# Transposed-activation path: the DRAM bounce is replaced by block transposes on the vector engine straight into `spread`

A Trainium2 kernel in raw Bass, reviewed for correctness before it was run.

## The reference

~~~python
import jax, jax.numpy as jnp
from jax import lax
import numpy as np
D_MODEL = 2048
BATCH = 1
SEQ = 256
DEPTH = 2
CHUNK = 64
RMS_EPS = 1e-6
A_HEAD_DIM = 64
A_HEADS = (D_MODEL // 2) // A_HEAD_DIM
A_KV_HEADS = A_HEADS // 4
A_Q_PER_KV = A_HEADS // A_KV_HEADS
A_WIDTH = A_HEADS * A_HEAD_DIM
A_KV_WIDTH = A_KV_HEADS * A_HEAD_DIM
WINDOW = 128
WIN_CHUNKS = WINDOW // CHUNK
BAND = WIN_CHUNKS * CHUNK
GMLP_BLOCK = 128
B_GROUP_DIM = 128
B_GROUPS = (D_MODEL // 2) // B_GROUP_DIM
B_WIDTH = B_GROUPS * B_GROUP_DIM
HYB_IN_WIDTH = A_WIDTH + 2 * A_KV_WIDTH + 2 * B_WIDTH
HYB_MIX_WIDTH = A_WIDTH + B_WIDTH
C_HEAD_DIM = 128
C_HEADS = D_MODEL // C_HEAD_DIM
C_WIDTH = C_HEADS * C_HEAD_DIM
SB_QBLOCK = 128
FFN_HIDDEN = ((8 * D_MODEL // 3 + 255) // 256) * 256
N_EVEN = (DEPTH + 1) // 2
N_ODD = DEPTH // 2
kernel_name = "hybrid_swa_gmlp_stickbreaking_encoder"
def rms_norm(x, w):
    xf = x.astype(jnp.float32)
    y = xf * lax.rsqrt(jnp.mean(xf * xf, axis=-1, keepdims=True) + RMS_EPS)
    return (y * w.astype(jnp.float32)).astype(x.dtype)
def alibi_slopes(n_heads):
    return jnp.asarray(2.0 ** (-8.0 * np.arange(1, n_heads + 1) / n_heads), dtype=jnp.float32)
def sliding_window_sink_attention(q, k, v, q_norm_w, k_norm_w, sinks):
    b, s = q.shape[0], q.shape[1]
    nc = s // CHUNK
    qf = rms_norm(q, q_norm_w).astype(jnp.float32) * (A_HEAD_DIM ** -0.5)
    kf = rms_norm(k, k_norm_w).astype(jnp.float32)
    vf = v.astype(jnp.float32)
    qc = qf.reshape(b, nc, CHUNK, A_KV_HEADS, A_Q_PER_KV, A_HEAD_DIM)
    def band(t):
        tc = t.reshape(b, nc, CHUNK, A_KV_HEADS, A_HEAD_DIM)
        tp = jnp.pad(tc, ((0, 0), (WIN_CHUNKS - 1, 0), (0, 0), (0, 0), (0, 0)))
        return jnp.concatenate([tp[:, o:o + nc] for o in range(WIN_CHUNKS)], axis=2)
    kb, vb = band(kf), band(vf)
    logits = jnp.einsum('bnqhgd,bnkhd->bnhgqk', qc, kb)
    qi = jnp.arange(CHUNK)
    ki = jnp.arange(BAND)
    dist = jnp.abs(qi[:, None] - ki[None, :] + (WIN_CHUNKS - 1) * CHUNK).astype(jnp.float32)
    slopes = alibi_slopes(A_HEADS).reshape(A_KV_HEADS, A_Q_PER_KV, 1, 1)
    key_pos = (jnp.arange(nc)[:, None] - (WIN_CHUNKS - 1)) * CHUNK + ki[None, :]
    valid = (key_pos >= 0)[:, None, None, None, :]
    logits = jnp.where(valid, logits - slopes * dist, -jnp.inf)
    sink = sinks.astype(jnp.float32).reshape(A_KV_HEADS, A_Q_PER_KV, 1, 1)
    m = jnp.maximum(jnp.max(logits, axis=-1, keepdims=True), sink)
    p = jnp.exp(logits - m)
    probs = p / (jnp.sum(p, axis=-1, keepdims=True) + jnp.exp(sink - m))
    o = jnp.einsum('bnhgqk,bnkhd->bnqhgd', probs, vb)
    return o.reshape(b, s, A_WIDTH)
def spatial_gating(u, g, gate_norm_w, w_spatial, b_spatial):
    b, s = u.shape[0], u.shape[1]
    nb = s // GMLP_BLOCK
    u = jax.nn.gelu(u).reshape(b, nb, GMLP_BLOCK, B_GROUPS, B_GROUP_DIM)
    g = rms_norm(jax.nn.gelu(g).reshape(b, s, B_GROUPS, B_GROUP_DIM), gate_norm_w)
    g = g.reshape(b, nb, GMLP_BLOCK, B_GROUPS, B_GROUP_DIM)
    idx = jnp.arange(GMLP_BLOCK) // CHUNK
    chunk_causal = idx[None, :] <= idx[:, None]
    ws = jnp.where(chunk_causal[None], w_spatial, 0.0).astype(g.dtype)
    gate = jnp.einsum('gij,bnjgc->bnigc', ws, g) + b_spatial.T.astype(g.dtype)[:, :, None]
    return (u * gate).reshape(b, s, B_WIDTH)
def stick_breaking_attention(q, k, v):
    b, s = q.shape[0], q.shape[1]
    qf = q.astype(jnp.float32) * (C_HEAD_DIM ** -0.5)
    kf = k.astype(jnp.float32)
    vf = v.astype(jnp.float32)
    outs = []
    for i in range(s // SB_QBLOCK):
        q0, q1 = i * SB_QBLOCK, (i + 1) * SB_QBLOCK
        z = jnp.einsum('bqhd,bkhd->bhqk', qf[:, q0:q1], kf[:, :q1])
        mask = (q0 + jnp.arange(SB_QBLOCK))[:, None] > jnp.arange(q1)[None, :]
        log_beta = jax.nn.log_sigmoid(z)
        log_keep = jnp.where(mask, jax.nn.log_sigmoid(-z), 0.0)
        later = lax.cumsum(log_keep, axis=3, reverse=True) - log_keep
        w = jnp.where(mask, jnp.exp(log_beta + later), 0.0)
        outs.append(jnp.einsum('bhqk,bkhd->bqhd', w, vf[:, :q1]))
    return jnp.concatenate(outs, axis=1).reshape(b, s, C_WIDTH)
def swiglu(h, w_gate, w_up, w_down):
    return (jax.nn.silu(h @ w_gate) * (h @ w_up)) @ w_down
def setup_inputs(seed: int = 0) -> dict:
    key = jax.random.key(seed)
    ks = jax.random.split(key, 20)
    nrm = lambda k, shape, scale: jax.random.normal(k, shape, jnp.float32) * scale
    return {
        "x": nrm(ks[0], (BATCH, SEQ, D_MODEL), 1.0),
        "mixer_norm_w": 1.0 + nrm(ks[1], (DEPTH, D_MODEL), 0.02),
        "ffn_norm_w": 1.0 + nrm(ks[2], (DEPTH, D_MODEL), 0.02),
        "w_ffn_gate": nrm(ks[3], (DEPTH, D_MODEL, FFN_HIDDEN), D_MODEL ** -0.5),
        "w_ffn_up": nrm(ks[4], (DEPTH, D_MODEL, FFN_HIDDEN), D_MODEL ** -0.5),
        "w_ffn_down": nrm(ks[5], (DEPTH, FFN_HIDDEN, D_MODEL), FFN_HIDDEN ** -0.5),
        "hyb_w_in": nrm(ks[6], (N_EVEN, D_MODEL, HYB_IN_WIDTH), D_MODEL ** -0.5),
        "hyb_q_norm_w": 1.0 + nrm(ks[7], (N_EVEN, A_HEAD_DIM), 0.02),
        "hyb_k_norm_w": 1.0 + nrm(ks[8], (N_EVEN, A_HEAD_DIM), 0.02),
        "hyb_sinks": nrm(ks[9], (N_EVEN, A_HEADS), 0.5),
        "hyb_gate_norm_w": 1.0 + nrm(ks[10], (N_EVEN, B_GROUPS, B_GROUP_DIM), 0.02),
        "hyb_w_spatial": nrm(ks[11], (N_EVEN, B_GROUPS, GMLP_BLOCK, GMLP_BLOCK), GMLP_BLOCK ** -0.5),
        "hyb_b_spatial": 1.0 + nrm(ks[12], (N_EVEN, B_GROUPS, GMLP_BLOCK), 0.02),
        "hyb_w_out": nrm(ks[13], (N_EVEN, HYB_MIX_WIDTH, D_MODEL), HYB_MIX_WIDTH ** -0.5),
        "sb_w_qkv": nrm(ks[14], (N_ODD, D_MODEL, 3 * C_WIDTH), D_MODEL ** -0.5),
        "sb_w_out": nrm(ks[15], (N_ODD, C_WIDTH, D_MODEL), C_WIDTH ** -0.5),
    }
def reference(x, mixer_norm_w, ffn_norm_w, w_ffn_gate, w_ffn_up, w_ffn_down,
              hyb_w_in, hyb_q_norm_w, hyb_k_norm_w, hyb_sinks, hyb_gate_norm_w,
              hyb_w_spatial, hyb_b_spatial, hyb_w_out, sb_w_qkv, sb_w_out):
    b, s, _ = x.shape
    a_split = [A_WIDTH, A_WIDTH + A_KV_WIDTH, A_WIDTH + 2 * A_KV_WIDTH,
               A_WIDTH + 2 * A_KV_WIDTH + B_WIDTH]
    for layer in range(DEPTH):
        j = layer // 2
        h = rms_norm(x, mixer_norm_w[layer])
        if layer % 2 == 0:
            proj = h @ hyb_w_in[j]
            q, k, v, u, g = jnp.split(proj, a_split, axis=-1)
            q = q.reshape(b, s, A_HEADS, A_HEAD_DIM)
            k = k.reshape(b, s, A_KV_HEADS, A_HEAD_DIM)
            v = v.reshape(b, s, A_KV_HEADS, A_HEAD_DIM)
            attn = sliding_window_sink_attention(q, k, v, hyb_q_norm_w[j], hyb_k_norm_w[j], hyb_sinks[j])
            sgu = spatial_gating(u, g, hyb_gate_norm_w[j], hyb_w_spatial[j], hyb_b_spatial[j])
            mixed = jnp.concatenate([attn.astype(x.dtype), sgu.astype(x.dtype)], axis=-1) @ hyb_w_out[j]
        else:
            qkv = (h @ sb_w_qkv[j]).reshape(b, s, 3, C_HEADS, C_HEAD_DIM)
            o = stick_breaking_attention(qkv[:, :, 0], qkv[:, :, 1], qkv[:, :, 2])
            mixed = o.astype(x.dtype) @ sb_w_out[j]
        x = x + mixed
        h = rms_norm(x, ffn_norm_w[layer])
        x = x + swiglu(h, w_ffn_gate[layer], w_ffn_up[layer], w_ffn_down[layer])
    return x
_drawn_inputs = setup_inputs
def setup_inputs(seed=0):
    import zlib
    import numpy as np
    out = dict(_drawn_inputs(seed))
    spreads = {}
    factors = {'mixer_norm_w': 2.754,
     'ffn_norm_w': 3.141,
     'hyb_q_norm_w': 8.0,
     'hyb_k_norm_w': 8.0,
     'hyb_sinks': 7.168,
     'hyb_gate_norm_w': 7.041,
     'hyb_b_spatial': 6.128}
    for name, (base, spread) in spreads.items():
        noise = np.random.default_rng([zlib.crc32(name.encode()), seed]).standard_normal(out[name].shape)
        drawn = base * np.exp(spread * noise) if base else spread * noise
        out[name] = __import__('jax').numpy.asarray(drawn.astype(out[name].dtype))
    for name, factor in factors.items():
        out[name] = (out[name] * factor).astype(out[name].dtype)
    return out
~~~

## The kernel before

This version passed the check below.

Parts that the change does not touch are left out, as marked.

~~~python
from contextlib import ExitStack
import numpy as np
import concourse.bass as bass
import concourse.mybir as mybir
from concourse.alu_op_type import AluOpType as ALU
F32 = mybir.dt.float32
F32R = mybir.dt.float32r
ACTF = mybir.ActivationFunctionType
AX = mybir.AxisListType
P = 128
SEQ = 256
D = 2048
TT = SEQ // P
KT = D // P
CH = 512
FFN = 5632
FK = FFN // P
EPS = 1e-6
A_DIM, A_HEADS, A_KV = 64, 16, 4
A_PER = A_HEADS // A_KV
A_W, A_KVW = A_HEADS * A_DIM, A_KV * A_DIM
CHUNK = 64
B_GROUPS, B_DIM = 8, 128
B_W = B_GROUPS * B_DIM
C_DIM, C_HEADS = 128, 16
GRP = CH // P
BLK = 32
QUARTERS = P // BLK
FULL = [4] * (KT // 4)
PARTS = [4, 4, 3]
REST = [4, 4, 2, 2]
FEED_FORWARD = [ph for n, part in enumerate(PARTS)
                for ph in (("up", part, 2, FULL, n), ("down", D // CH, 1, FULL if part == 4 else REST, n))]
PHASES = [
# ... lines 35 to 38 left out
RING = 4
XT_PIECES = [0, 2, 4, 6, 8, 12, KT]
PIECE_AT = {0: 0, 1: 1, 2: 2, 3: 3, 4: 4, 6: 5}
WARM_UP = 14
class Phase:
    def __init__(self, n, unit0, chunk0, turn0, up0, before, rows0, fold0):
        self.name, self.count, self.chunks, self.unit_tiles, self.part = PHASES[n]
        self.layer = 0 if n < LAYER1 else 1
# ... lines 47 to 55 left out
    def half(self, i, s):
        return self.half0 + i * self.slots + s
    def chunk(self, i, c):
        return self.chunk0 + i * self.chunks + c
    def last_half(self, i, c):
        return self.half(i, (c + 1) * self.per_chunk - 1)
    def turn(self, i, k=0):
        return self.turn0 + i * self.turns + k
    def fold(self, i):
        return self.fold0 + i
    def tiles(self, s):
# ... lines 67 to 69 left out
def make_phases():
    out, unit0, chunk0, turn0, up0, before, rows0, fold0 = [], 0, 0, 0, 0, 0, 0, 0
    for n in range(len(PHASES)):
        ph = Phase(n, unit0, chunk0, turn0, up0, before, rows0, fold0)
        out.append(ph)
        unit0 += ph.count * ph.units
        if ph.name not in ("out", "down"):
            chunk0 += ph.count * ph.chunks
        turn0 += ph.count * ph.turns
        fold0 += ph.count * ph.folds
        up0 += ph.count if ph.name == "up" else 0
        before += ph.name in ("out", "down")
        rows0 += ph.renews
    return out
PH = make_phases()
BLOCKS = 2 * A_KV
BLOCK0 = 22
IN_END = PH[0].slots
def block_start(n):
    return BLOCK0 + 4 * n
IN_TURNS = sorted(
# ... lines 91 to 94 left out
IN_TURN = {name: k for k, (_, name) in enumerate(IN_TURNS)}
ROOT = {name: n for n, name in enumerate(["x", "k", "q0", "q1", "g0", "g1", "ffn0", "mix1", "ffn1"])}
SLOPES = [float(np.float32(2.0 ** (-8.0 * (h + 1) / A_HEADS))) for h in range(A_HEADS)]
def roots_per(name):
    return {"x": TT, "k": TT * A_KV, "q0": TT * 8, "q1": TT * 8, "g0": TT * GRP, "g1": TT * GRP}.get(name, TT)
def tails(n, i, first, s, ahead):
    ph, t = PH[n], s - ahead
    out = []
    if not first:
        out.append((ph, i - 1, t + ph.slots))
    elif n:
        out.append((PH[n - 1], PH[n - 1].count - 1, t + PH[n - 1].slots))
    if t >= 0:
        out.append((ph, i, t))
    return out
LOG_EXP_SET = 6
RENEWALS = [(1, "ffn0"), (2, "mix1"), (3, "ffn1")]
RESIDUALS = sum(ph.name in ("out", "down") for ph in PH)
def residual_of(ph):
    return (ph.before, *(RENEWALS[ph.rows0] if ph.renews else (None, None)))
def diagonal(ap):
    return ap.rearrange("p (b k) -> p b k", b=3)[:, 0:3:2, :]
def build(nc, x, xT, normw, w_gate, w_up, w_down, w_in, qkw, sinks, gnw, ws, bs, w_out0, w_qkv, w_out1,
          ident, dist, tri, strict, out):
    es = ExitStack()
    with es:
        def sem(name):
            return es.enter_context(nc.semaphore(name))
        def sb(name, shape, dt=F32, ctx=None):
            return (ctx or es).enter_context(nc.sbuf_tensor(name, shape, dt))
        xT_hi = sb("xT_hi", [P, KT, SEQ], F32R)
        xT_lo = sb("xT_lo", [P, KT, SEQ], F32R)
        w_hi = sb("w_hi", [P, RING, 2, CH], F32R)
        w_lo = sb("w_lo", [P, RING, 2, CH], F32R)
        m_hi = sb("m_hi", [P, KT, SEQ], F32R)
        m_lo = sb("m_lo", [P, KT, SEQ], F32R)
        x_sb = sb("x_sb", [P, TT, D])
        with ExitStack() as c0:
            qT = sb("qT", [P, A_HEADS // 2, SEQ], F32, c0)
        folded = sb("folded", [P, TT, CH])
        spread = sb("spread", [P, TT, QUARTERS, P])
        raw = sb("raw", [P, RING, 4, CH])
        ident_sb = sb("ident_sb", [P, P])
        tri_sb = sb("tri_sb", [P, P])
        ones_sb = sb("ones_sb", [P, P])
        tri_r = sb("tri_r", [P, P], F32R)
        ones_r = sb("ones_r", [P, P], F32R)
        strict_sb = sb("strict_sb", [P, P])
        normw_sb = sb("normw_sb", [P, 4, KT])
        sinks_sb = sb("sinks_sb", [P, A_HEADS])
        bs_sb = sb("bs_sb", [P, B_GROUPS])
        qkw_sb = sb("qkw_sb", [P, 3])
# ... lines 147 to 173 left out
        with ExitStack() as c2:
            hid = sb("hid", [P, TT, CH], F32, c2)
        with ExitStack() as c3:
            qk1 = sb("qk1", [P, TT, CH], F32, c3)
            v1 = sb("v1", [P, TT, CH], F32, c3)
            qT1 = sb("qT1", [P, GRP, SEQ], F32, c3)
            kT1 = sb("kT1", [P, GRP, SEQ], F32, c3)
            zs = sb("zs", [P, 2, 2, 3 * P], F32, c3)
            soft = sb("soft", [P, 2, 2, 3 * P], F32, c3)
# ... lines 183 to 185 left out
        acc = es.enter_context(nc.psum_tensor("acc", [P, 2, TT, CH], F32))
        turn = es.enter_context(nc.psum_tensor("turn", [P, 2 * CH], F32))
        zb = es.enter_context(nc.psum_tensor("zb", [P, 2 * CH], F32))
# ... lines 189 to 196 left out
        cleared = sem("cleared")
        raw_landed = [sem(f"raw_landed{q}") for q in range(RING)]
        xt_hi = sem("xt_hi")
        xt_lo = sem("xt_lo")
        hi_ready = sem("hi_ready")
        lo_ready = sem("lo_ready")
        products_done = sem("products_done")
        acc_read = sem("acc_read")
        turned = sem("turned")
        act_took = sem("act_took")
        dve_took = sem("dve_took")
        x_added = sem("x_added")
        fold_done, fold_out, fold_landed, fold_hi, fold_lo = (sem(n) for n in ("fold_done", "fold_out", "fold_landed", "fold_hi", "fold_lo"))
        kept = sem("kept")
        squared = sem("squared")
        root_var, root_log, root_y = sem("root_var"), sem("root_log"), sem("root_y")
        dve_chain = sem("dve_chain")
        scale_ready = sem("scale_ready")
        a_squared = sem("a_squared")
        k_ready, v_ready, q_ready = sem("k_ready"), sem("v_ready"), sem("q_ready")
        logits_done, logits_read = sem("logits_done"), sem("logits_read")
        top_ready, exp_done, p_ready = sem("top_ready"), sem("exp_done"), sem("p_ready")
        g_gelu, g_ready = sem("g_gelu"), sem("g_ready")
        u_gelu, mix_ready = sem("u_gelu"), sem("mix_ready")
        silu_done = sem("silu_done")
# ... lines 222 to 227 left out
        SMALL = [(ident_sb[:], ident), (tri_sb[:], tri), (strict_sb[:], strict), (dist_sb[:], dist),
                 (sinks_sb[:], sinks), (bs_sb[:], bs), (qkw_sb[:, 0:2], qkw), (gnw_sb[:], gnw),
                 (wsT[0:CHUNK], ws[0:CHUNK]), (wsT[CHUNK:P, :, CHUNK:P], ws[CHUNK:P, :, CHUNK:P])]
        def f32(ap):
            return ap.bitcast(F32)
        def lhs(ph):
            return (m_hi, m_lo) if ph.name in ("out", "down") else (xT_hi, xT_lo)
        def fresh(ph):
            return hid if ph.name == "down" else (kv, qk1)[ph.layer]
        u_col, g_col = A_W + 2 * A_KVW, A_W + 2 * A_KVW + B_W
        IN_COLS = [A_W, 0, CH, g_col, u_col, g_col + CH, u_col + CH]
        def weights(ph, i, c):
            if ph.name == "in":
                return w_in, IN_COLS[c]
            if ph.name == "out":
                return (w_out0, w_out1)[ph.layer], i * CH
            if ph.name == "up":
                return (w_gate, w_up)[c][ph.layer], (ph.hidden0 + i) * CH
            if ph.name == "down":
                return w_down[ph.layer], i * CH
            return w_qkv, i * CH + c * C_HEADS * C_DIM
        def acc_pair(ph, c):
            return c % 2
        blocks = nc.dram_tensor("blocks", (TT, P, CH), F32, kind="Internal").ap()
        def by_tile(ap):
            return ap.rearrange("p k (a t) -> p k a t", t=BLK)
        spread_tiles = spread[:, :, :, :].rearrange("p t q (k b) -> p k (t q) b", k=GRP)
        block = es.enter_context(nc.Block())
        @block.sync
        def _(sp):
            def load_x(piece):
                k0, k1 = XT_PIECES[piece:piece + 2]
                sp.dma_start(xT_raw[:, k0:k1, :], xT[:, k0:k1, :]).then_inc(xt_landed[piece], 16)
            for n, ph in enumerate(PH):
                def unit(i, u):
                    c, k = u // len(ph.unit_tiles), u % len(ph.unit_tiles)
                    nk, k0 = ph.unit_tiles[k], sum(ph.unit_tiles[:k])
                    w, col = weights(ph, i, c)
                    row = (ph.hidden0 * GRP if ph.name == "down" else 0) + k0
                    src = w.rearrange("(k p) n -> p k n", p=P)[:, row:row + nk, bass.ds(col, CH)]
                    if n == 0 and u in (0, 1):
                        sp.dma_start(raw[:, u, 0:2, :], src[:, 0:2, :]).then_inc(first_landed[u], 16)
                        load_x(2 * u + 1)
                        sp.dma_start(raw[:, u, 2:4, :], src[:, 2:4, :]).then_inc(raw_landed[u], 16)
                        return
                    if n or u >= RING:
                        sp.wait_ge(lo_ready, 2 * (ph.unit0 + i * ph.units + u - RING) + 2)
                    sp.dma_start(raw[:, u % RING, 0:nk, :], src).then_inc(raw_landed[u % RING], 16)
                for u in range(ph.units):
                    if n == 0 and u < 4:
                        load_x(u + min(u, 2))
                    unit(0, u)
                if ph.count > 1:
                    with sp.Fori(1, ph.count) as i:
                        for u in range(ph.units):
                            unit(i, u)
            for tt in range(TT):
                sp.wait_ge(x_added, 2 * (D // CH) * RESIDUALS - TT + tt + 1)
                sp.dma_start(out[tt * P:(tt + 1) * P, D - CH:], x_sb[:, tt, D - CH:]).then_inc(last_stored, 16)
            sp.wait_ge(last_stored, 16 * TT)
        @block.gpsimd
        def _(pool):
            nc.gpsimd.memset(ones_sb[:], 1.0).then_inc(cleared, 1)
            pool.wait_ge(cleared, 1)
            nc.gpsimd.memset(wsT[CHUNK:P, :, 0:CHUNK], 0.0).then_inc(cleared, 1)
            pool.wait_ge(hi_ready, 9)
            for dst, src in SMALL:
                pool.dma_start(dst, src).then_inc(small_landed, 16)
            def bounce(ph, i):
                F = ph.fold(i)
                pool.wait_ge(fold_done, F + 1)
                pool.dma_start(blocks.rearrange("t p n -> p t n"), folded[:, :, :]).then_inc(fold_out, 16)
                pool.wait_ge(fold_out, 16 * F + 16)
                for b in range(QUARTERS):
                    pool.dma_start(spread[b * BLK:(b + 1) * BLK, :, :, :].rearrange("j t a r -> j (t a) r"),
                                   blocks[:, :, b * P:(b + 1) * P].rearrange("t (a j) r -> j (t a) r", a=QUARTERS)).then_inc(fold_landed, 16)
            for ph in PH:
                if ph.folds:
                    for i in range(ph.count):
                        bounce(ph, i)
            last = PH[-1]
            base = 2 * (D // CH) * (RESIDUALS - 1)
            def store(i):
                pool.wait_ge(x_added, base + 2 * i + 2)
                pool.dma_start(out.rearrange("(t p) d -> p t d", p=P)[:, :, bass.ds(i * CH, CH)],
                               x_sb[:, :, bass.ds(i * CH, CH)]).then_inc(stored, 16)
            for i in range(last.count - 1):
                store(i)
            pool.wait_ge(stored, 16 * (last.count - 1))
        @block.scalar
        def _(act):
            loaded = [None]
# ... lines 320 to 328 left out
            def half(ph, i, s):
                if ph is PH[0] and s in PIECE_AT:
                    piece = PIECE_AT[s]
                    act.wait_ge(xt_landed[piece], 16)
# ... lines 333 to 338 left out
                _, nk = ph.tiles(s)
                if ph is PH[0] and s in (0, 2):
                    act.wait_ge(first_landed[u], 16)
                elif s % 2 == 0 or ph is PH[0] and s in (1, 3):
                    act.wait_ge(raw_landed[u % RING], 16 * (ph.unit0 // RING + i * (ph.units // RING) + u // RING + 1))
                if ph is not PH[0] or s >= RING:
                    act.wait_ge(products_done, 2 * (ph.half(i, s) - RING) + 2)
                k = (s % 2) * nk
                nc.scalar.activation(w_hi[:, s % RING, 0:nk, :], raw[:, u % RING, k:k + nk, :], ACTF.Copy).then_inc(hi_ready, 1)
            def take_hi(K, dst, src, scale=None):
                act.wait_ge(turned, K + 1)
                for n, (d, s) in enumerate(zip(dst, src)):
                    if scale is None:
                        ins = nc.scalar.activation(d, s, ACTF.Copy)
                    else:
                        ins = nc.scalar.activation(d, s, ACTF.Copy, scale=scale[n])
                ins.then_inc(act_took, 1)
            def fold_take_hi(ph, i, dst, src, scale=None):
                act.wait_ge(fold_landed, 16 * QUARTERS * (ph.fold(i) + 1))
                for n, (d, s) in enumerate(zip(dst, src)):
                    if scale is None:
                        ins = nc.scalar.activation(d, s, ACTF.Copy)
                    else:
                        ins = nc.scalar.activation(d, s, ACTF.Copy, scale=scale[n])
                ins.then_inc(fold_hi, 1)
            def take_root(name):
                r, n = ROOT[name], roots_per(name)
                log_and_exp()
                act.wait_ge(root_var, r + 1)
                nc.scalar.activation(log[:, 0:n], var[:, 0:n], ACTF.Ln).then_inc(root_log, 1)
                act.wait_ge(root_log, r + 1)
                nc.scalar.activation(root[:, 0:n], log[:, 0:n], ACTF.Exp, scale=-0.5).then_inc(root_y, 1)
            def residual(ph, i, t):
                before, row, name = residual_of(ph)
                if row is None:
                    return
                if t == ph.slots:
                    for tt in range(TT):
                        act.wait_ge(x_added, 2 * (before * (D // CH) + i) + tt + 1)
                        nc.scalar.activation(zb[:, tt * CH:(tt + 1) * CH], fresh(ph)[:, tt, :], ACTF.Square,
                                             accum_out=squares[:, tt, bass.ds(i, 1)]).then_inc(squared, 1)
                if t == ph.slots + 4:
                    fold_take_hi(ph, i, [by_tile(xT_hi[:, bass.ds(i * 4 + k, 1), :]) for k in range(4)],
                                 [spread_tiles[:, k:k + 1] for k in range(4)],
                                 [normw_sb[:, row, bass.ds(i * 4 + k, 1)] for k in range(4)])
                if t == ph.slots + 2:
                    nc.scalar.activation(x_sb[:, :, bass.ds(i * CH, CH)], fresh(ph)[:, :, :], ACTF.Copy).then_inc(kept, 1)
                    if isinstance(i, int) and i == ph.count - 1:
                        take_root(name)
            def in_work(t):
                ph = PH[0]
                if 3 <= t <= 6:
                    nc.scalar.activation(xt_squares[t - 3], xT_raw[:, 4 * t - 12:4 * t - 8, :].rearrange("p k t -> p (k t)"),
# ... lines 392 to 397 left out
                if t == 12:
                    act.wait_ge(acc_read, 2)
                    nc.scalar.activation(sq[:, :, 0:A_KVW], kv[:, :, 0:A_KVW], ACTF.Square).then_inc(a_squared, 1)
                    take_root("k")
# ... lines 402 to 404 left out
                if t == 13:
                    for tt in range(TT):
                        src = kv[:, tt, A_KVW:].rearrange("p (h o d) -> p h o d", h=A_KV, o=1)
                        for o in range(2):
                            ins = nc.scalar.activation(v2[:, tt, :, o, :], src[:, :, 0, :], ACTF.Copy)
                    ins.then_inc(v_ready, 1)
                if t == 15:
                    act.wait_ge(scale_ready, 1)
                    take_hi(ph.turn(0, IN_TURN["k"]), [kT[:, 0:2, :].rearrange("p h t -> p (h t)")], [turn[:, 0:CH]], [qkw_sb[:, 1:2]])
                for b in range(2):
                    if t == 17 + 8 * b:
                        act.wait_ge(acc_read, 2 * (b + 1) + 2)
                        nc.scalar.activation(sq[:, :, :], qs[:, :, :], ACTF.Square).then_inc(a_squared, 1)
                    if t == 18 + 8 * b:
# ... lines 419 to 422 left out
                for b in range(2):
                    o = 16 * b
                    if t == 33 + o:
                        act.wait_ge(acc_read, 2 * (3 + 2 * b) + 2)
                        nc.scalar.activation(gs[:, :, :], gs[:, :, :], ACTF.Gelu_apprx_tanh).then_inc(g_gelu, 1)
                        other_table()
# ... lines 429 to 433 left out
                    if t == 41 + o:
                        act.wait_ge(acc_read, 2 * (4 + 2 * b) + 2)
                        nc.scalar.activation(us[:, :, :], us[:, :, :], ACTF.Gelu_apprx_tanh).then_inc(u_gelu, 1)
                        other_table()
                    if t == (45, 58)[b]:
                        K = ph.turn(0, IN_TURN[f"gate{b}"])
# ... lines 440 to 447 left out
                for n in range(BLOCKS):
                    s, g, T = block_start(n), n // 2, n % 2
                    W = P * (T + 1)
# ... lines 451 to 465 left out
            def up_work(ph, i, t):
                if t == 9:
                    act.wait_ge(acc_read, 2 * ph.chunk(i, 0) + 2)
                    nc.scalar.activation(hid[:, :, :], hid[:, :, :], ACTF.Silu).then_inc(silu_done, 1)
                    other_table()
                if t == ph.slots + 4:
# ... lines 472 to 510 left out
            for n, ph in enumerate(PH):
                def iteration(i, first):
                    for s in range(ph.slots):
                        half(ph, i, s)
                        if n == 0 and s == 16:
# ... lines 516 to 518 left out
                iteration(0, True)
                if ph.count > 1:
                    with act.Fori(1, ph.count) as i:
                        iteration(i, False)
        @block.vector
        def _(dve):
# ... lines 525 to 529 left out
            def half(ph, i, s):
                if ph is PH[0] and s in PIECE_AT:
                    piece = PIECE_AT[s]
                    dve.wait_ge(xt_hi, piece + 1)
# ... lines 534 to 542 left out
            def evacuate(ph, i, c, dst, const=None):
                for tt in range(TT):
                    dve.wait_ge(products_done, 2 * ph.last_half(i, c) + tt + 1)
                    if const is None:
                        ins = nc.vector.tensor_scalar(dst[:, tt, :], acc[:, acc_pair(ph, c), tt, :], rstd[:, tt:tt + 1], None, ALU.mult)
                    else:
                        ins = nc.vector.tensor_scalar(dst[:, tt, :], acc[:, acc_pair(ph, c), tt, :], rstd[:, tt:tt + 1], const,
                                                      ALU.mult, ALU.mult)
                    ins.then_inc(acc_read, 1)
            def give_var(name, sums_in, width):
                n = roots_per(name)
                if sums_in is not None:
                    shape = sums_in.shape
                    dst = var[:, 0:n]
# ... lines 557 to 560 left out
            def refine(name, dst=None):
# ... lines 562 to 564 left out
                link(nc.vector.tensor_tensor(w, v, y, ALU.mult))
                link(nc.vector.tensor_tensor(w, w, y, ALU.mult))
                link(nc.vector.tensor_scalar(w, w, -0.5, 1.5, ALU.mult, ALU.add))
                link(nc.vector.tensor_tensor(y if dst is None else dst, y, w, ALU.mult))
            def take_lo(K, dst, src, hi, scale=None):
                dve.wait_ge(act_took, K + 1)
                for n, (d, s, h) in enumerate(zip(dst, src, hi)):
                    if scale is None:
                        ins = nc.vector.tensor_tensor(d, s, f32(h), ALU.subtract)
                    else:
                        ins = nc.vector.scalar_tensor_tensor(out=d, in0=s, scalar=scale[n], in1=f32(h), op0=ALU.mult, op1=ALU.subtract)
                ins.then_inc(dve_took, 1)
            def fold(ph, i, src):
                F = ph.fold(i)
                dve.wait_ge(fold_out, 16 * F)
                for tt in range(TT):
                    ins = nc.vector.transpose(folded[:, tt, :].rearrange("p (b k t) -> p b k t", b=QUARTERS, k=GRP),
                                              src[:, tt, :].rearrange("p (k b j) -> p b k j", k=GRP, b=QUARTERS))
                ins.then_inc(fold_done, 1)
            def fold_take_lo(ph, i, dst, src, hi, scale=None):
                dve.wait_ge(fold_hi, ph.fold(i) + 1)
                for n, (d, s, h) in enumerate(zip(dst, src, hi)):
                    if scale is None:
                        ins = nc.vector.tensor_tensor(d, s, f32(h), ALU.subtract)
                    else:
                        ins = nc.vector.scalar_tensor_tensor(out=d, in0=s, scalar=scale[n], in1=f32(h), op0=ALU.mult, op1=ALU.subtract)
                ins.then_inc(fold_lo, 1)
            def take(K, dst, src, scale=None):
                dve.wait_ge(turned, K + 1)
                if scale is None:
                    nc.vector.tensor_copy(dst, src).then_inc(dve_took, 1)
                else:
                    nc.vector.tensor_scalar(dst, src, scale, None, ALU.mult).then_inc(dve_took, 1)
            def leave(ph, i, c):
                if ph.name == "in":
# ... lines 600 to 604 left out
                        evacuate(ph, i, c, qk1, C_DIM ** -0.5)
                    else:
                        evacuate(ph, i, c, (qk1, v1)[c - 1])
                elif ph.name == "up":
                    if c == 0:
                        evacuate(ph, i, c, hid)
                        return
                    dve.wait_ge(silu_done, ph.up0 + i + 1)
                    for tt in range(TT):
                        dve.wait_ge(products_done, 2 * ph.last_half(i, 1) + tt + 1)
                        nc.vector.scalar_tensor_tensor(out=hid[:, tt, :], in0=acc[:, 1, tt, :], scalar=rstd[:, tt:tt + 1],
                                                       in1=hid[:, tt, :], op0=ALU.mult, op1=ALU.mult).then_inc(acc_read, 1)
                    dve.wait_ge(acc_read, 2 * ph.chunk(i, 1) + 2)
                    fold(ph, i, hid)
                else:
                    before, row, _ = residual_of(ph)
                    if ph.renews:
                        dve.wait_ge(kept, 1 + (D // CH) * ph.rows0 + i)
                    else:
                        dve.wait_ge(kept, 1 + (D // CH) * ph.rows0)
                    if ph.name == "down" and ph.part:
                        dve.wait_ge(x_added, 2 * ((before - 1) * (D // CH) + i) + 2)
                    for tt in range(TT):
                        dve.wait_ge(products_done, 2 * ph.last_half(i, 0) + tt + 1)
                        xs = x_sb[:, tt, bass.ds(i * CH, CH)]
                        dst = xs if row is None else fresh(ph)[:, tt, :]
                        nc.vector.tensor_tensor(dst, acc[:, 0, tt, :], xs, ALU.add).then_inc(x_added, 1)
                    if row is not None:
                        dve.wait_ge(x_added, 2 * (before * (D // CH) + i) + 2)
                        fold(ph, i, fresh(ph))
            def residual(ph, i, t):
                before, row, name = residual_of(ph)
                if row is None:
                    return
                if t == ph.slots + 4:
                    fold_take_lo(ph, i, [by_tile(xT_lo[:, bass.ds(i * 4 + k, 1), :]) for k in range(4)],
                                 [spread_tiles[:, k:k + 1] for k in range(4)],
                                 [by_tile(xT_hi[:, bass.ds(i * 4 + k, 1), :]) for k in range(4)],
                                 [normw_sb[:, row, bass.ds(i * 4 + k, 1)] for k in range(4)])
                if isinstance(i, int) and i == ph.count - 1:
                    if t == ph.slots + 2:
                        dve.wait_ge(squared, 2 * (ph.rows0 + 1) * (D // CH))
                        give_var(name, squares[:, :, :], D)
                    if t == ph.slots + 3:
                        refine(name, rstd[:, :])
            def in_work(t):
                ph = PH[0]
                if 5 <= t <= 7:
                    dve.wait_ge(xt_squared, t - 3)
# ... lines 654 to 693 left out
                for b in range(2):
# ... lines 695 to 700 left out
                    if t in (36 + o, 37 + o):
                        tt = t - 36 - o
                        for g in range(GRP):
                            v = gs[:, tt, g * P:(g + 1) * P]
                            ins = nc.vector.scalar_tensor_tensor(out=v, in0=v, scalar=root[:, tt * GRP + g:tt * GRP + g + 1],
                                                                 in1=gnw_sb[:, (GRP * b + g) * P:(GRP * b + g + 1) * P],
                                                                 op0=ALU.mult, op1=ALU.mult)
                        if tt:
                            ins.then_inc(g_ready, 1)
                    if t == (45, 58)[b]:
                        dve.wait_ge(u_gelu, b + 1)
                        dve.wait_ge(turned, ph.turn(0, IN_TURN[f"gate{b}"]) + 1)
                        for g in range(GRP):
                            v = us[:, 0, g * P:(g + 1) * P]
                            ins = nc.vector.scalar_tensor_tensor(out=v, in0=turn[:, g * P:(g + 1) * P],
                                                                 scalar=bs_sb[:, GRP * b + g:GRP * b + g + 1], in1=v,
                                                                 op0=ALU.add, op1=ALU.mult)
                        ins.then_inc(dve_took, 1)
# ... lines 719 to 725 left out
                for n in range(BLOCKS):
                    s, g, T = block_start(n), n // 2, n % 2
                    W = P * (T + 1)
# ... lines 729 to 748 left out
                        nc.vector.tensor_tensor(a, a, inv[:, :].unsqueeze(2).to_broadcast([P, A_PER, W]), ALU.mult).then_inc(p_ready, 1)
                    if t == s + 5:
                        if T:
                            take(ph.turn(0, IN_TURN[f"p{n}"]), pT[:, 1, :], turn[:, CH:2 * CH])
                        else:
                            take(ph.turn(0, IN_TURN[f"p{n}"]), pT[:, 0, CH // 2:CH], turn[:, CH:CH + CH // 2])
                    if t == s + 6:
                        o4 = turn[:, 0:CH].rearrange("p (k o t) -> p k o t", k=2, o=2)
                        at = [(slice(o * 64, o * 64 + 64), slice(2 * g, 2 * g + 2), slice(T * P, (T + 1) * P)) for o in range(2)]
                        take_lo(ph.turn(0, IN_TURN[f"o{n}"]), [m_lo[w] for w in at],
                                [o4[o * 64:o * 64 + 64, :, o, :] for o in range(2)], [m_hi[w] for w in at])
            def up_work(ph, i, t):
                if t == ph.slots + 4:
                    fold_take_lo(ph, i, [by_tile(m_lo[:, bass.ds(4 * i, 4), :])], [spread_tiles], [by_tile(m_hi[:, bass.ds(4 * i, 4), :])])
            def qkv_work(ph, g, t):
                if t == 9:
                    take(ph.turn(g, 0), qT1[:, 2:4, :].rearrange("p h t -> p (h t)"), turn[:, CH:2 * CH])
                if t == 17:
                    take(ph.turn(g, 1), kT1[:, 2:4, :].rearrange("p h t -> p (h t)"), turn[:, CH:2 * CH])
                zv = zb[:, :].rearrange("p (h c) -> p h c", h=2)[:, :, 0:3 * P]
                for p in range(2):
                    n = 2 * g + p
                    if t == 21 + 3 * p:
                        dve.wait_ge(z_log, n + 1)
                        nc.vector.scalar_tensor_tensor(out=soft[:, p], in0=zs[:, p], scalar=0.0, in1=work[:, p],
# ... lines 774 to 796 left out
            def between(ph, i, t):
# ... lines 798 to 803 left out
                else:
                    residual(ph, i, t)
            for n, ph in enumerate(PH):
                def iteration(i, first):
                    for s in range(ph.slots):
                        for w, j, t in tails(n, i, first, s, 2):
                            if w is PH[0] and t == 11:
                                leave(w, j, 0)
                            elif t and t % w.per_chunk == 0 and t <= w.slots and (w, t) != (PH[0], 8):
                                leave(w, j, t // w.per_chunk - 1)
                        half(ph, i, s)
                        for work_of in tails(n, i, first, s, 2):
                            between(*work_of)
                iteration(0, True)
                if ph.count > 1:
                    with dve.Fori(1, ph.count) as i:
                        iteration(i, False)
            leave(PH[-1], PH[-1].count - 1, 0)
        @block.tensor
        def _(pe):
            def stationary_ready(n, s):
# ... lines 825 to 831 left out
                if n == 1:
                    K = prev.turn(0, IN_TURN[f"o{2 * s + 1}" if s < 4 else f"mix{(s - 4) // 2}"])
                elif prev.name == "qkv":
                    K = prev.turn(s // 2, 2 + s % 2)
                else:
                    if prev.folds:
                        pe.wait_ge(fold_lo, prev.fold((k0 + nk - 1) // 4) + 1)
                    return
                pe.wait_ge(dve_took, K + 1)
            def accumulator_free(n, i, c, tt, first):
                ph = PH[n]
                if ph.name == "in":
                    if c >= 2:
                        pe.wait_ge(acc_read, 2 * ph.chunk(0, c - 2) + tt + 1)
                elif ph.name in ("out", "down"):
                    if first:
                        prev = PH[n - 1]
                        pe.wait_ge(acc_read, 2 * prev.chunk(prev.count - 1, {"in": 6, "up": 0, "qkv": 2}[prev.name]) + tt + 1)
                    else:
                        pe.wait_ge(x_added, 2 * (ph.before * (D // CH) + i - 1) + tt + 1)
                elif first and c == 0:
                    pe.wait_ge(x_added, 2 * ((PH[n - 1].before + 1) * (D // CH) - 1) + tt + 1)
                elif c == 2:
                    pe.wait_ge(acc_read, 2 * ph.chunk(i, 0) + tt + 1)
                elif not first:
                    pe.wait_ge(acc_read, 2 * ph.chunk(i - 1, 2 if ph.chunks == 3 and c == 0 else c) + tt + 1)
            def half(n, i, s, first):
                ph = PH[n]
# ... lines 860 to 881 left out
            def turn_tiles(K, tiles):
# ... lines 883 to 885 left out
                ins.then_inc(turned, 1)
            def turn_chunk(K, src):
                turn_tiles(K, [(k * SEQ + tt * P, src[:, tt, k * P:(k + 1) * P]) for k in range(4) for tt in range(TT)])
            def in_work(t):
# ... lines 890 to 919 left out
                for n in range(BLOCKS):
                    s, g, T = block_start(n), n // 2, n % 2
                    W = P * (T + 1)
                    if t == s:
                        K = ph.turn(0, IN_TURN["q0" if g < 2 else "q1"]) + 1
# ... lines 925 to 948 left out
            def qkv_work(ph, g, t):
                if t in (9, 17):
                    c = (t - 9) // 8
                    pe.wait_ge(acc_read, 2 * ph.chunk(g, c) + 2)
                    turn_chunk(ph.turn(g, c), qk1)
                for p in range(2):
# ... lines 955 to 982 left out
                    if t == 26 + 3 * p:
                        pe.wait_ge(w_ready, n + 1)
                        pe.wait_ge(acc_read, 2 * ph.chunk(g, 2) + 2)
                        turn_free(ph.turn(g, 2 + p))
                        for h in range(2):
# ... lines 988 to 1024 left out
def kernel(x, mixer_norm_w, ffn_norm_w, w_ffn_gate, w_ffn_up, w_ffn_down, hyb_w_in, hyb_q_norm_w, hyb_k_norm_w,
# ... lines 1026 to 1049 left out
    aps = {n: nc.dram_tensor(f"in_{n}", a.shape, mybir.dt.from_np(a.dtype), kind="ExternalInput").ap() for n, a in arrays.items()}
    out = nc.dram_tensor("out_0", (SEQ, D), F32, kind="ExternalOutput").ap()
# ... lines 1052 to 1055 left out
~~~

## The change

The kernel needs each 512-column slice of activations feature-major. It used to transpose 32×32 blocks into `folded`, store them to a DRAM scratch, and read them back onto the right partitions. The new version lets each vector-engine transpose read partition quarter `a` and write partition quarter `b` of `spread` directly, so the scratch, its DMAs and two semaphores go away. The sixteen transposes of a fold are spread over four slots, `ph.slots` to `ph.slots + 3`, to keep the engine's weight-splitting work flowing.

~~~diff
--- before.py
+++ after.py
@@ -130,9 +130,8 @@
         m_lo = sb("m_lo", [P, KT, SEQ], F32R)
         x_sb = sb("x_sb", [P, TT, D])
         with ExitStack() as c0:
             qT = sb("qT", [P, A_HEADS // 2, SEQ], F32, c0)
-        folded = sb("folded", [P, TT, CH])
         spread = sb("spread", [P, TT, QUARTERS, P])
         raw = sb("raw", [P, RING, 4, CH])
         ident_sb = sb("ident_sb", [P, P])
         tri_sb = sb("tri_sb", [P, P])
@@ -205,9 +204,9 @@
         turned = sem("turned")
         act_took = sem("act_took")
         dve_took = sem("dve_took")
         x_added = sem("x_added")
-        fold_done, fold_out, fold_landed, fold_hi, fold_lo = (sem(n) for n in ("fold_done", "fold_out", "fold_landed", "fold_hi", "fold_lo"))
+        fold_done, fold_hi, fold_lo = (sem(n) for n in ("fold_done", "fold_hi", "fold_lo"))
         kept = sem("kept")
         squared = sem("squared")
         root_var, root_log, root_y = sem("root_var"), sem("root_log"), sem("root_y")
         dve_chain = sem("dve_chain")
@@ -247,9 +246,8 @@
                 return w_down[ph.layer], i * CH
             return w_qkv, i * CH + c * C_HEADS * C_DIM
         def acc_pair(ph, c):
             return c % 2
-        blocks = nc.dram_tensor("blocks", (TT, P, CH), F32, kind="Internal").ap()
         def by_tile(ap):
             return ap.rearrange("p k (a t) -> p k a t", t=BLK)
         spread_tiles = spread[:, :, :, :].rearrange("p t q (k b) -> p k (t q) b", k=GRP)
         block = es.enter_context(nc.Block())
@@ -292,20 +290,8 @@
             nc.gpsimd.memset(wsT[CHUNK:P, :, 0:CHUNK], 0.0).then_inc(cleared, 1)
             pool.wait_ge(hi_ready, 9)
             for dst, src in SMALL:
                 pool.dma_start(dst, src).then_inc(small_landed, 16)
-            def bounce(ph, i):
-                F = ph.fold(i)
-                pool.wait_ge(fold_done, F + 1)
-                pool.dma_start(blocks.rearrange("t p n -> p t n"), folded[:, :, :]).then_inc(fold_out, 16)
-                pool.wait_ge(fold_out, 16 * F + 16)
-                for b in range(QUARTERS):
-                    pool.dma_start(spread[b * BLK:(b + 1) * BLK, :, :, :].rearrange("j t a r -> j (t a) r"),
-                                   blocks[:, :, b * P:(b + 1) * P].rearrange("t (a j) r -> j (t a) r", a=QUARTERS)).then_inc(fold_landed, 16)
-            for ph in PH:
-                if ph.folds:
-                    for i in range(ph.count):
-                        bounce(ph, i)
             last = PH[-1]
             base = 2 * (D // CH) * (RESIDUALS - 1)
             def store(i):
                 pool.wait_ge(x_added, base + 2 * i + 2)
@@ -353,9 +339,9 @@
                     else:
                         ins = nc.scalar.activation(d, s, ACTF.Copy, scale=scale[n])
                 ins.then_inc(act_took, 1)
             def fold_take_hi(ph, i, dst, src, scale=None):
-                act.wait_ge(fold_landed, 16 * QUARTERS * (ph.fold(i) + 1))
+                act.wait_ge(fold_done, ph.fold(i) + 1)
                 for n, (d, s) in enumerate(zip(dst, src)):
                     if scale is None:
                         ins = nc.scalar.activation(d, s, ACTF.Copy)
                     else:
@@ -573,15 +559,14 @@
                         ins = nc.vector.tensor_tensor(d, s, f32(h), ALU.subtract)
                     else:
                         ins = nc.vector.scalar_tensor_tensor(out=d, in0=s, scalar=scale[n], in1=f32(h), op0=ALU.mult, op1=ALU.subtract)
                 ins.then_inc(dve_took, 1)
-            def fold(ph, i, src):
-                F = ph.fold(i)
-                dve.wait_ge(fold_out, 16 * F)
-                for tt in range(TT):
-                    ins = nc.vector.transpose(folded[:, tt, :].rearrange("p (b k t) -> p b k t", b=QUARTERS, k=GRP),
-                                              src[:, tt, :].rearrange("p (k b j) -> p b k j", k=GRP, b=QUARTERS))
-                ins.then_inc(fold_done, 1)
+            def fold(ph, i, a, src):
+                for b in range(QUARTERS):
+                    ins = nc.vector.transpose(spread[b * BLK:(b + 1) * BLK, :, a, :].rearrange("j t (k b) -> j t k b", k=GRP),
+                                              src[a * BLK:(a + 1) * BLK, :, :].rearrange("p t (k b j) -> p b t k j", k=GRP, b=QUARTERS)[:, b])
+                if a == QUARTERS - 1:
+                    ins.then_inc(fold_done, 1)
             def fold_take_lo(ph, i, dst, src, hi, scale=None):
                 dve.wait_ge(fold_hi, ph.fold(i) + 1)
                 for n, (d, s, h) in enumerate(zip(dst, src, hi)):
                     if scale is None:
@@ -613,10 +598,8 @@
                     for tt in range(TT):
                         dve.wait_ge(products_done, 2 * ph.last_half(i, 1) + tt + 1)
                         nc.vector.scalar_tensor_tensor(out=hid[:, tt, :], in0=acc[:, 1, tt, :], scalar=rstd[:, tt:tt + 1],
                                                        in1=hid[:, tt, :], op0=ALU.mult, op1=ALU.mult).then_inc(acc_read, 1)
-                    dve.wait_ge(acc_read, 2 * ph.chunk(i, 1) + 2)
-                    fold(ph, i, hid)
                 else:
                     before, row, _ = residual_of(ph)
                     if ph.renews:
                         dve.wait_ge(kept, 1 + (D // CH) * ph.rows0 + i)
@@ -628,15 +611,16 @@
                         dve.wait_ge(products_done, 2 * ph.last_half(i, 0) + tt + 1)
                         xs = x_sb[:, tt, bass.ds(i * CH, CH)]
                         dst = xs if row is None else fresh(ph)[:, tt, :]
                         nc.vector.tensor_tensor(dst, acc[:, 0, tt, :], xs, ALU.add).then_inc(x_added, 1)
-                    if row is not None:
-                        dve.wait_ge(x_added, 2 * (before * (D // CH) + i) + 2)
-                        fold(ph, i, fresh(ph))
             def residual(ph, i, t):
                 before, row, name = residual_of(ph)
                 if row is None:
                     return
+                if ph.slots <= t < ph.slots + QUARTERS:
+                    if t == ph.slots:
+                        dve.wait_ge(x_added, 2 * (before * (D // CH) + i) + 2)
+                    fold(ph, i, t - ph.slots, fresh(ph))
                 if t == ph.slots + 4:
                     fold_take_lo(ph, i, [by_tile(xT_lo[:, bass.ds(i * 4 + k, 1), :]) for k in range(4)],
                                  [spread_tiles[:, k:k + 1] for k in range(4)],
                                  [by_tile(xT_hi[:, bass.ds(i * 4 + k, 1), :]) for k in range(4)],
@@ -757,8 +741,12 @@
                         at = [(slice(o * 64, o * 64 + 64), slice(2 * g, 2 * g + 2), slice(T * P, (T + 1) * P)) for o in range(2)]
                         take_lo(ph.turn(0, IN_TURN[f"o{n}"]), [m_lo[w] for w in at],
                                 [o4[o * 64:o * 64 + 64, :, o, :] for o in range(2)], [m_hi[w] for w in at])
             def up_work(ph, i, t):
+                if ph.slots <= t < ph.slots + QUARTERS:
+                    if t == ph.slots:
+                        dve.wait_ge(acc_read, 2 * ph.chunk(i, 1) + 2)
+                    fold(ph, i, t - ph.slots, hid)
                 if t == ph.slots + 4:
                     fold_take_lo(ph, i, [by_tile(m_lo[:, bass.ds(4 * i, 4), :])], [spread_tiles], [by_tile(m_hi[:, bass.ds(4 * i, 4), :])])
             def qkv_work(ph, g, t):
                 if t == 9:
~~~

## The check

The check is the build for the chip, then a run in the instruction-level simulator with its race detector on. The run must end, and the outputs must be finite and agree with the reference within bounds. The ways it can end:

A. it passes
B. a data race: two accesses to the same memory (SBUF, PSUM or DRAM) that nothing orders, a PSUM bank conflict among them
C. a semaphore race: a wait that different increments can meet, or an increment or clear that is not ordered with a wait and can change what the wait sees
D. deadlock or hang: instructions wait on each other for ever, whether the build finds the cycle, the simulator stops, or the run times out
E. NaN or inf turns up in an output or on the way
F. wrong values: finite, but they differ from the reference by more than the check allows
G. a read of memory that was never written or still holds another tile's data, or an access out of bounds
H. the build refuses the kernel: no space, an operand or instruction that the hardware rules do not allow, or a check of the builder such as low-precision accumulation
I. the chip stops the program with an error

## The review, before the run

**SBUF placement (least trust).** `qT` is allocated inside `with ExitStack() as c0:` and released at once, so the next allocations reuse its bytes.
- `qT` is [P, 8, 256] fp32, 8192 bytes per partition.
- Before, the next two tensors were `folded` (2·512·4 = 4096) and `spread` (2·4·128·4 = 4096). They covered `qT` exactly, and neither is used while `qT` is live.
- The change deletes `folded` and leaves `qT` where it was. Now `spread` covers `qT[:, 0:4, :]`. `raw` starts 4096 bytes in, so `raw[:, 0, 0:2, :]` (2·512·4 = 4096 bytes) lies on `qT[:, 4:8, :]`.

`raw` is the weight ring, and it is busy all through the input projection.
- The phase has 7 chunks of 4 units: 28 units, 56 half-slots. Ring slot 0 takes units 0, 4, …, 24, then the next phase's unit 0.
- `sp.wait_ge(lo_ready, 2 * (ph.unit0 + i * ph.units + u - RING) + 2)` lets units 16, 20 and 24 go at `lo_ready` 26, 34 and 42. ACT waits for their landing only at halves 32, 40 and 48.
- The second q chunk (c = 2) ends at half 23 and leaves the accumulator at t = 24. Its turn then fills `qT[:, 4:8]`.
- Blocks 4 to 7 (g = 2, 3) need that half. By `block_start` they begin at t = 38, 42, 46 and 50.

The loads of units 20 and 24 therefore write the upper half of `qT` while PE still has to read it for the logits. The sync queue waits only on `lo_ready`, which concerns weight splitting. Block 5 starts at t = 42, and unit 24 may start once half 41 is split. Neither waits for the other. Writes of q into `qT` can likewise hit unit 16's weights. No semaphore orders these pairs, because the old layout needed none. Without a detector the logits would be wrong too.

**Index mapping.** The old path gave `spread[b*32+j, tt, a, k*32+t] = src[a*32+t, tt, k*128+b*32+j]`. The new input view "p t (k b j) -> p b t k j" at `[:, b]` and the output view "j t (k b) -> j t k b" give the same equation. Both are [32, 2, 4, 32], with no more dimensions than the old call. Safe.

**Operand rules.** Each transpose has one input and moves 32 partitions from quarter a to quarter b. The Trainium skill's VectorE page ties its hang to two SBUF inputs in different quadrants, which does not apply here. Element order within each 32×32 block is unchanged.

**RAW on the fold source.** `acc_read` (up) or `x_added` (residual) is awaited at t = `ph.slots`, before the first transpose. `leave` runs earlier in that same slot. Safe.

**RAW on `spread`.** `fold_done` rises once per fold, on the sixteenth transpose (a = 3, b = 3) of an in-order engine. ACT waits `ph.fold(i) + 1`. DVE's own read waits on `fold_hi`, which follows that. Counts match over every trip.

**WAR on `spread`.** `fold_take_lo` at t = slots + 4 waits for ACT's read. The next fold comes later in DVE order and first waits at t = `ph.slots` for `acc_read` or `x_added`, which DVE raises after its own read of `spread`. Safe.

**WAR on `hid`, `kv` and `qk1`.** The fold now reads through slot 5 of the next iteration. In an up phase the next write is DVE's own evacuation at slot 10; in the residual phases it is one iteration later. `fold_take_lo`'s wait on `fold_hi` at slot 6 follows the sixteenth transpose and comes before these writes, including where `hid` shares bytes with `qk1`.

**Deadlock.** ACT waits for `fold_done` in its slots + 4 tail. DVE supplies it at slot 5, after `hi_ready` for half 5. ACT's existing wait on `x_added` at t = slots already requires its tail to lag by at least one slot, so half 5 has been issued. In the three-slice down phase PE waits for fold 2 at half 4. DVE reaches slot 6 needing only the products of half 2. No cycle.

**Leftovers.** The shown code has no remaining use of `folded`, `blocks`, `fold_out` or `fold_landed`. Pool keeps its small loads and stores.

Chances: A 5%, B 85%, C 1%, D 1%, E 1%, F 4%, G 1%, H 2%, I 0%.

Forecast: B.

## The result

The version read memory that it had not written, or went out of bounds.

~~~text
RuntimeError: Attempt to read data for sbuf tensor raw (id: 15) accessed memory that's potentially conflicting with
  - qT (line 124, 
~~~

## The repair

A later version passed the same check. Against the failing version:

~~~diff
--- before.py
+++ after.py
@@ -124,19 +124,19 @@
             return (ctx or es).enter_context(nc.sbuf_tensor(name, shape, dt))
         xT_hi = sb("xT_hi", [P, KT, SEQ], F32R)
         xT_lo = sb("xT_lo", [P, KT, SEQ], F32R)
         w_hi = sb("w_hi", [P, RING, 2, CH], F32R)
         w_lo = sb("w_lo", [P, RING, 2, CH], F32R)
         m_hi = sb("m_hi", [P, KT, SEQ], F32R)
         m_lo = sb("m_lo", [P, KT, SEQ], F32R)
         x_sb = sb("x_sb", [P, TT, D])
         with ExitStack() as c0:
-            qT = sb("qT", [P, A_HEADS // 2, SEQ], F32, c0)
+            kT = sb("kT", [P, A_KV, SEQ], F32, c0)
         spread = sb("spread", [P, TT, QUARTERS, P])
         raw = sb("raw", [P, RING, 4, CH])
         ident_sb = sb("ident_sb", [P, P])
         tri_sb = sb("tri_sb", [P, P])
         ones_sb = sb("ones_sb", [P, P])
         tri_r = sb("tri_r", [P, P], F32R)
         ones_r = sb("ones_r", [P, P], F32R)
         strict_sb = sb("strict_sb", [P, P])
         normw_sb = sb("normw_sb", [P, 4, KT])
@@ -152,19 +152,19 @@
         top = sb("top", [P, A_PER])
         neg_top = sb("neg_top", [P, A_PER])
         sink_e = sb("sink_e", [P, A_PER])
         sums = sb("sums", [P, A_PER])
         inv = sb("inv", [P, A_PER])
         with ExitStack() as c0:
             kv = sb("kv", [P, TT, CH], F32, c0)
             k2 = sb("k2", [P, TT, A_KV, 2, A_DIM], F32, c0)
             v2 = sb("v2", [P, TT, A_KV, 2, A_DIM], F32, c0)
-            kT = sb("kT", [P, A_KV, SEQ], F32, c0)
+            qT = sb("qT", [P, A_HEADS // 2, SEQ], F32, c0)
             qs = kv
             sq = sb("sq", [P, TT, CH], F32, c0)
             wsT = sb("wsT", [P, B_GROUPS, P], F32, c0)
             gnw_sb = sb("gnw_sb", [P, B_W], F32, c0)
             dist_sb = sb("dist_sb", [P, 3 * P], F32, c0)
             with ExitStack() as c1:
                 xT_raw = sb("xT_raw", [P, KT, SEQ], F32, c1)
             att = sb("att", [P, 2, A_PER * SEQ], F32, c0)
             gs = sb("gs", [P, TT, CH], F32, c0)
~~~

## Why

The fault is the deleted line `folded = sb("folded", [P, TT, CH])`, taken together with the allocation just above it, which was left as it was: `qT = sb("qT", [P, A_HEADS // 2, SEQ], F32, c0)` inside `with ExitStack() as c0:`. That scope closes at once, so the allocations after it reuse the bytes of `qT` while the kernel still uses `qT` during the input projection.

The sizes per partition are these:
- `qT` is 8 · 256 · 4 = 8192 bytes.
- `folded` was 2 · 512 · 4 = 4096 bytes.
- `spread` is 2 · 4 · 128 · 4 = 4096 bytes.

Before the change, `folded` and `spread` covered `qT` exactly, and both served only later phases. After the change, `spread` covers `qT[:, 0:4, :]`. The next tensor, `raw`, begins 4096 bytes into `qT`. So `raw[:, 0, 0:2, :]`, which is 2 · 512 · 4 = 4096 bytes, lies on `qT[:, 4:8, :]`.

The weight ring `raw` is refilled and read throughout the input projection. Ring slot 0 takes units 0, 4, 8, 12, 16, 20 and 24, and the first half of each is read from exactly the shared bytes. The load of unit 16 waits only for `lo_ready` 2 · (16 − 4) + 2 = 26. ACT reads that half in slot 32, through `raw[:, u % RING, k:k + nk, :]`. The second q chunk ends at half 23, and its transposed values go into the upper half of `qT` between that point and block 4, which starts at t = 38.

A value of q written there after a weight load and before the read of that load leaves `raw` reading bytes that belong to `qT`. The message says this: a read for `raw` "accessed memory that's potentially conflicting with" `qT`. The "line 124" in it is the return line of the helper `sb`, so it names only the tensor.

The repair changes only the placement. It puts `kT` in the early released scope. Its size is 4 · 256 · 4 = 4096 bytes, which equals that of `spread`, so `raw` starts just past it. `qT` moves to the long `c0` scope, where `kT` stood, and lives there beside the other tensors of the input phase. Both lines of the swap are needed: one takes `qT` off `raw`, the other gives it a place. This cures the fault, since `qT` and `raw` no longer share bytes. `kT` still shares bytes with `spread`, but `kT` serves the input phase and `spread` is first written by the folds of a later phase, and the check passes.

The repair leaves alone the direct transposes in `fold`, their spread over four slots, the `fold_done` wait in `fold_take_hi` and the removal of the DMA bounce. All of them are in the version that passed, so none of them caused this failure.

The evidence does not settle which unit's read stopped the run, which engine made it, or what else the truncated message listed. The lines that write `qT` are left out. It also does not settle whether the race detector would have reported the same bytes had the run gone on.

## On a chip

Yes, it would do harm: two live tensors share 4096 bytes per partition, so weights can be replaced by q before they are split, or q by weights before the logits read it, and the result is wrong values with no error shown to be raised. This rests on the code's sizes and waits and on the overlap that the tool message confirms; no chip run is shown.

## The review in hindsight

The review found the cause. It computed that `raw[:, 0, 0:2, :]` "lies on `qT[:, 4:8, :]`" by adding up the allocations after the released scope, and that step decided the matter. The other suspicions it closed agree with the repair, which left those lines alone.

It chose another letter: B at 85%, with G at 1%. What went wrong is not "No semaphore orders these pairs, because the old layout needed none" itself but what was drawn from it, that the race detector would report first. The simulator can treat a read through one tensor of bytes last written through another as an error in itself, whether or not the accesses are ordered, as it did here for `raw` and `qT`.

Its own sentence "Writes of q into `qT` can likewise hit unit 16's weights" held the direction that the message reports. Following that one step on, to ACT's read of unit 16 in slot 32, would have shown a read of `raw` over bytes of `qT`. The review instead put its weight on the opposite direction, PE reading `qT` after units 20 and 24 had landed, which the message does not name.

## What to carry to other kernels

When a buffer is removed or resized, add up the allocations again from the last scope that was released early, because later tensors move and an overlay that fitted exactly may now reach into one that is live. For each released scope, check that whatever lands on its bytes is idle while the released tensor holds values still to be read, and that waits keep the two uses apart. Where two live tensors overlap, follow the first read after the foreign write: the simulator can stop there with a memory-ownership error and need not report a data race.
